# A change to a kernel

A Trainium2 kernel in raw Bass. Each change is traced through the code before it is run; then its result is given, and at the end why.

## The inputs

From the reference program:

~~~python
D_MODEL = 1024
BATCH = 1
SEQ = 1024
DEPTH = 1
N_MEM = 256
HEAD_DIM = 64
N_DIL_HEADS = 8
N_FOX_HEADS = 8
DIL_WIDTH = N_DIL_HEADS * HEAD_DIM
FOX_WIDTH = N_FOX_HEADS * HEAD_DIM
MIX_WIDTH = DIL_WIDTH + FOX_WIDTH
IN_WIDTH = 3 * DIL_WIDTH + 3 * FOX_WIDTH + N_FOX_HEADS
DIL_CONFIGS = ((128, 1), (512, 4), (2048, 16))
BLOCK = 128
N_XATTN_HEADS = 4
XATTN_HEAD_DIM = D_MODEL // N_XATTN_HEADS
D_FF = 4 * D_MODEL
EPS = 1e-6
NEG = -1e30
kernel_name = "hybrid_dilated_fox_block"
_drawn_inputs = setup_inputs
def setup_inputs(seed: int = 0) -> dict:
    key = jax.random.key(seed)
    ks = jax.random.split(key, 16)
    f32 = jnp.float32
    def w(k, shape):
        return jax.random.normal(k, shape, f32) * shape[0] ** -0.5
    def gain(k):
        return 1.0 + 0.05 * jax.random.normal(k, (D_MODEL,), f32)
    return {
        "x": jax.random.normal(ks[0], (BATCH, SEQ, D_MODEL), f32),
        "mem": jax.random.normal(ks[1], (BATCH, N_MEM, D_MODEL), f32),
        "g_mix": gain(ks[2]),
        "w_in": w(ks[3], (D_MODEL, IN_WIDTH)),
        "b_forget": 0.1 * jax.random.normal(ks[4], (N_FOX_HEADS,), f32),
        "w_out": w(ks[5], (MIX_WIDTH, D_MODEL)),
        "g_xattn": gain(ks[6]),
        "g_mem": gain(ks[7]),
        "w_xq": w(ks[8], (D_MODEL, N_XATTN_HEADS * XATTN_HEAD_DIM)),
        "w_xk": w(ks[9], (D_MODEL, N_XATTN_HEADS * XATTN_HEAD_DIM)),
        "w_xv": w(ks[10], (D_MODEL, N_XATTN_HEADS * XATTN_HEAD_DIM)),
        "w_xo": w(ks[11], (N_XATTN_HEADS * XATTN_HEAD_DIM, D_MODEL)),
        "g_mlp": gain(ks[12]),
        "w_up": w(ks[13], (D_MODEL, D_FF)),
        "w_down": w(ks[14], (D_FF, D_MODEL)),
        "g_final": gain(ks[15]),
    }
def setup_inputs(seed=0):
    import zlib
    import numpy as np
    out = dict(_drawn_inputs(seed))
    spreads = {}
    factors = {'b_forget': 2.707, 'g_xattn': 8.0, 'g_mem': 7.854, 'g_mlp': 6.335}
    for name, (base, spread) in spreads.items():
        noise = np.random.default_rng([zlib.crc32(name.encode()), seed]).standard_normal(out[name].shape)
        drawn = base * np.exp(spread * noise) if base else spread * noise
        out[name] = __import__('jax').numpy.asarray(drawn.astype(out[name].dtype))
    for name, factor in factors.items():
        out[name] = (out[name] * factor).astype(out[name].dtype)
    return out
~~~

## The kernel

This version passes the check below. Parts that the changes do not touch are left out, as marked.

~~~python
import math
from contextlib import ExitStack
import numpy as np
import concourse.bass as bass
from concourse import mybir
P = 128
T = 1024
D = 1024
KT = D // P
TT = T // P
HALF = 512
N_MEM = 256
MT = N_MEM // P
HEAD = 64
PAIRS = 8
STEPS = 16
# ... lines 17 to 24 left out
V_, Q_, K_, GATE_ = range(4)
PAIR_TILES = ((V_, 0), (V_, 1), (Q_, 0), (K_, 0), (Q_, 1), (K_, 1))
FIRST_TILES = ((V_, 0), (Q_, 0), (K_, 0), (GATE_, 0), (GATE_, 1), (V_, 1), (Q_, 1), (K_, 1))
PRODUCTS = 3 * KT
KEY_BLOCKS = (1, 2, 3, 8, 1, 8, 2, 7, 4, 7, 3, 6, 4, 6, 5, 5)
STEP = tuple((KEY_BLOCKS[:u].count(n), n - 1) for u, n in enumerate(KEY_BLOCKS))
S_BLOCKS = 11
def gaps():
    room = []
    for u in range(STEPS):
        n, n1 = KEY_BLOCKS[u], KEY_BLOCKS[(u + 1) % STEPS]
        first = 1.0 + 0.15 * n
        room += [first, max(0.2, 2.3 + 0.18 * n1 - 0.07 * n - first)]
    return room
def pair_steps(has_next):
    room = gaps()
    total = PRODUCTS * len(PAIR_TILES) if has_next else 0
    order = []
    done = early = 0
    complete = None
    for u in range(STEPS):
        if u + 1 < STEPS or has_next:
            order.append(("QK", u + 1))
        order.append(("T", u))
        if u in VT_STEPS and has_next:
            order.append(("VT", VT_STEPS.index(u)))
        if u == 0:
            order.append(("last", len(PAIR_TILES) - 1))
        if complete is not None:
            order.append(("tile", complete))
            complete = None
        for part in range(2):
            upto = round(total * sum(room[:2 * u + part + 1]) / sum(room))
            while done < upto:
                j, r0 = divmod(done, PRODUCTS)
                r1 = min(PRODUCTS, r0 + upto - done)
                order.append(("G", j, r0, r1))
                if r1 == PRODUCTS:
                    complete = j
                done += r1 - r0
            if not has_next:
                if u in Y_STEPS:
                    order.append(("Y", 2 * Y_STEPS.index(u) + part))
                elif u > Y_STEPS[-1] and part == 0:
                    upto = round(EARLY_PRODUCTS * (u - Y_STEPS[-1]) / (STEPS - 1 - Y_STEPS[-1]))
                    while early < upto:
                        t, r0 = divmod(early, Y_PRODUCTS)
# ... lines 72 to 79 stand in the diff
           ("T", 2), ("O", 0, 0), ("N", 4), ("S", 5),
           ("T", 3), ("O", 0, 1), ("N", 5), ("S", 6),
           ("T", 4), ("O", 1, 0), ("N", 6), ("S", 7),
           ("T", 5), ("O", 1, 1), ("N", 7),
           ("T", 6), ("O", 2, 0), ("T", 7), ("O", 2, 1), ("O", 3, 0), ("O", 3, 1)]
Q_LAST = ((0, 0), (1, 0), (0, 1), (1, 1))
Y_STEPS = (1, 2, 3, 4, 5, 6, 7, 8)
Y_PRODUCTS = 3 * (PAIRS - 1)
EARLY_PRODUCTS = 2 * Y_PRODUCTS - 4
VT_STEPS = (8, 10)
def hybrid_layer(nc, x, mem, g_mix, w_in, b_forget, w_out, g_xattn, g_mem, w_xq, w_xk, w_xv, w_xo,
                 g_mlp, w_up, w_down, g_final, ident_c, masks_c, bias_c, out):
    f32, f32r = mybir.dt.float32, mybir.dt.float32r
    ALU, ACT, AX = mybir.AluOpType, mybir.ActivationFunctionType, mybir.AxisListType
    x_t = x[0].rearrange("(t p) d -> t p d", p=P)
    out_t = out[0].rearrange("(t p) d -> t p d", p=P)
    mem_t = mem[0].rearrange("(t p) d -> t p d", p=P)
    def k_rows(w):
        return w.rearrange("(k p) n -> p k n", p=P)
    w_in_k, w_out_k, w_xq_k, w_xk_k, w_xv_k, w_xo_k, w_up_k = map(
        k_rows, (w_in, w_out, w_xq, w_xk, w_xv, w_xo, w_up))
    op_rows = nc.dram_tensor("op_rows", (D_FF // 256, 7, 2, P, HALF), f32).ap()
    bias_rows = nc.dram_tensor("bias_rows", (2 * PAIRS, 8, T), f32).ap()
    base = 16 * KB + 448
    def at(name, shape, dt, kb):
        return nc.alloc_sbuf_tensor_at(name, shape, dt, offset=base + int(kb * KB))
    act_hi = at("act_hi", [P, KT, T], f32r, 0)
    act_lo = at("act_lo", [P, KT, T], f32r, 32)
    X = at("X", [P, TT, D], f32, 64)
    ident = at("ident", [P, P], f32, 96)
    row_max = at("row_max", [P, 2], f32, 96.5)
    row_sum = at("row_sum", [P, 2], f32, 96.5625)
    sum_sq = at("sum_sq", [P, 2], f32, 96.625)
    var = at("var", [P, 2], f32, 96.6875)
    std = at("std", [P, 2], f32, 96.75)
    rstd0 = at("rstd0", [P, 2], f32, 96.8125)
    newt = at("newt", [P, 2, 2], f32, 96.875)
    rstd = at("rstd", [P, 2], f32, 96.9375)
    x_max = at("x_max", [P, 3, X_HEADS], f32, 97)
    x_neg = at("x_neg", [P, 3, X_HEADS], f32, 97.0625)
    x_sum = at("x_sum", [P, 3, X_HEADS], f32, 97.125)
    x_inv = at("x_inv", [P, 3, X_HEADS], f32, 97.1875)
    b_col = at("b_col", [8, 1], f32, 97.25)
    row_inv = at("row_inv", [P, 2], f32, 97.3125)
    slot_kb = [98, 106, 114, 134, 142, 150, 158, 166]
    w_hi = [at(f"w_hi{i}", [P, 1024], f32r, kb) for i, kb in enumerate(slot_kb)]
    w_lo = [at(f"w_lo{i}", [P, 1024], f32r, kb + 4) for i, kb in enumerate(slot_kb)]
    raw = [at(f"raw{i}", [P, 1024], f32, 122 + 4 * i) for i in range(2)]
    sets = [[134 + 32 * a + 16 * h for h in range(2)] for a in range(2)]
    qhl = [[at(f"qhl{a}{h}", [P, T], f32r, sets[a][h]) for h in range(2)] for a in range(2)]
    khh = [[at(f"khh{a}{h}", [P, T], f32r, sets[a][h] + 4) for h in range(2)] for a in range(2)]
    qb_ = [[at(f"qb{a}{h}", [HEAD + 4, T], f32r, sets[a][h] + 8) for h in range(2)] for a in range(2)]
    klb = [[at(f"klb{a}{h}", [HEAD + 4, T], f32r, sets[a][h] + 12) for h in range(2)] for a in range(2)]
# ... lines 133 to 139 stand in the diff
    raw_first = [at(f"raw_first{i}", [P, 1024], f32, 198 + 4 * i) for i in range(2)]
    gate_raw = at("gate_raw", [P, 1024], f32, 178)
    gate_hi = at("gate_hi", [P, 1024], f32r, 182)
    gate_lo = at("gate_lo", [P, 1024], f32r, 186)
    gate_z = at("gate_z", [8, T], f32, 190)
    gate_e = at("gate_e", [8, T], f32, 194)
    cum = at("cum", [8, T], f32, 202)
    cum_hi = at("cum_hi", [8, T], f32r, 166)
    cum_lo = at("cum_lo", [8, T], f32r, 170)
    a_hn = [at(f"a_hn{i}", [P, D], f32, 166 + 4 * i) for i in range(2)]
    a_gain = at("a_gain", [P, D], f32, 174)
    c_hn = [at(f"c_hn{i}", [P, D], f32, 174 + 4 * i) for i in range(2)]
    c_gain = at("c_gain", [P, D], f32, 182)
    x_hn = [at(f"x_hn{i}", [P, D], f32, kb) for i, kb in enumerate((186, 202))]
    x_gain = at("x_gain", [P, D], f32, 198)
    m_gain = at("m_gain", [P, D], f32, 186)
    m_in = at("m_in", [P, D], f32, 130)
    mT_hi = at("mT_hi", [P, KT, N_MEM], f32r, 190)
    mT_lo = at("mT_lo", [P, KT, N_MEM], f32r, 198)
    kx = at("kx", [P, KT, N_MEM], f32, 150)
    vx = at("vx", [P, MT, D], f32, 98)
    vxT = at("vxT", [P, 2, N_MEM], f32, 130)
    qx = at("qx", [P, KT, T], f32, 158)
    Sx = [at(f"Sx{i}", [P, X_HEADS, N_MEM], f32, kb) for i, kb in enumerate((106, 110, 130))]
    pTx = [at(f"pTx{i}", [P, 2 * X_HEADS, 2 * P], f32, 190 + 8 * i) for i in range(2)]
    a_sq = [at(f"a_sq{j}", [P, HALF], f32, 98 + 2 * j) for j in range(4)]
    a_sum = [at(f"a_sum{j}", [P, HALF], f32, 150 + 2 * j) for j in range(4)]
    a_hi = [at(f"a_hi{i}", [P, HALF], f32r, 158 + 4 * i) for i in range(7)]
    a_lo = [at(f"a_lo{i}", [P, HALF], f32r, 160 + 4 * i) for i in range(7)]
    early, late = slice(0, HALF), slice(HALF, T)
    def quarter_at(name, dt, kb):
        return at(name, [P, 4, HALF], dt, kb)[:]
    act_late = at("act_late", [P, KT, T], f32, 32)
    B11, B21 = quarter_at("qB11", f32, 186), quarter_at("qB21", f32, 122)
    B12, B22 = act_late[:, 0:4, late], act_late[:, 4:8, late]
    SB, shared = quarter_at("qSB", f32, 98), quarter_at("shared", f32, 194)
    opA = [(act_hi[:, 0:4, early], act_hi[:, 4:8, early]), (act_lo[:, 0:4, early], act_lo[:, 4:8, early]),
           (act_hi[:, 0:4, late], act_hi[:, 4:8, late])]
    opB = [(quarter_at(f"opB{i}_hi", f32r, kb), quarter_at(f"opB{i}_lo", f32r, kb + 8)) for i, kb in enumerate((134, 106))]
    f_hn = [at(f"f_hn{i}", [P, D], f32, 150 + 4 * i) for i in range(4)]
    f_gain = at("f_gain", [P, D], f32, 130)
    f_sq = at("f_sq", [P, D], f32, 166)
    with ExitStack() as ctx:
        def sem(name):
            return ctx.enter_context(nc.semaphore(name))
        psS = [ctx.enter_context(nc.psum_tensor(f"psS{i}", [P, 1024], f32)) for i in range(2)]
        psG = [ctx.enter_context(nc.psum_tensor(f"psG{i}", [P, HALF], f32)) for i in range(2)]
        psO = ctx.enter_context(nc.psum_tensor("psO", [P, 2, HALF], f32))
        psX = [psS[0][:], psS[1][:], psO[:].rearrange("p a n -> p (a n)")]
# ... lines 189 to 219 left out
        max_done = sem("max_done")
        exp_done = sem("exp_done")
        inv_done = sem("inv_done")
        tr_done = sem("tr_done")
        pT_done = sem("pT_done")
        pv_done = sem("pv_done")
        o_out = sem("o_out")
# ... lines 227 to 263 left out
        def S_of(u):
            n = KEY_BLOCKS[u % STEPS]
# ... lines 266 to 269 left out
        SPLIT_AT = {("T", 2): 1, ("PV", 6): 2, ("PV", 13): 3}
# ... lines 271 to 279 left out
        LAST_COL = (PAIRS - 1) * P
# ... lines 281 to 304 left out
        DOWN_GROUPS = D_FF // T
# ... lines 306 to 310 left out
        def sums_count(g, name):
            order = ("T1", "T2", "T3", "T4") if g == DOWN_GROUPS - 1 else ("T1", "T2", "T4", "T3")
            return 4 * g + order.index(name) + 1
# ... lines 314 to 316 left out
        def part_bank(n, s):
            low = (psS[0][:, 0:HALF], psS[0][:, HALF:T], psS[1][:, 0:HALF], psS[1][:, HALF:T])
            high = (psG[0][:], psG[1][:], psO[:, 0, :], psO[:, 1, :])
# ... lines 320 to 322 left out
        def y_part(e):
            if e < 2 * TT:
                t, part = divmod(e, 2)
                n = 4 - part
                return psG[part][:, 0:n * P].rearrange("p (k t) -> p k t", t=P), slice(4 * part, 4 * part + n), slice(t * P, (t + 1) * P)
            i = e - 2 * TT
            return psS[i][:, 0:HALF], PAIRS - 1, slice(i * HALF, (i + 1) * HALF)
# ... lines 330 to 334 left out
        def _(sp):
# ... lines 336 to 343 left out
            def bias(heads, par):
                for h, head in enumerate(heads):
                    for side, dst in ((0, qb_), (1, klb)):
                        rows4 = bias_rows[bass.ds(head, 1), 4 * side:4 * side + 4, :].rearrange("o r n -> (o r) n")
                        sp.dma_start(dst[par][h][HEAD:HEAD + 4, :].bitcast(f32), rows4).then_inc(bias_loaded[par], 16)
# ... lines 349 to 368 left out
            for i in range(2):
                cols_i = slice(MASK_COL + i * P, MASK_COL + (i + 1) * P)
# ... lines 371 to 399 left out
            def out_block(m):
                if m == 4:
                    sp.wait_ge(pv_done, PAIRS * STEPS)
# ... lines 403 to 440 left out
            def op_load(n):
                g, kind = part_kind(n)
                i = OPS.index(DOWN[kind][0])
                sp.wait_ge(op_stored[i], 32 * 4 * (g + 1))
                for part in range(2):
                    src = op_rows[4 * g:4 * g + 4, i, part, :, :].rearrange("k p n -> p k n")
                    sp.dma_start(opA[n % 3][part].bitcast(f32), src).then_inc(op_loaded[n % 3], 16)
# ... lines 448 to 462 left out
            for n in range(N_PARTS - 3):
# ... lines 464 to 466 left out
                if g + 1 < DOWN_GROUPS:
# ... lines 468 to 471 left out
                    elif pos == 3:
# ... lines 473 to 476 left out
                    elif pos == 4:
# ... lines 478 to 485 left out
        def _(pool):
            with pool.Fori(0, QUADS) as q:
                for i in range(7):
                    pool.wait_ge(a_lo_done, q * 7 + (i + 1))
                    for part, src in enumerate((a_hi[i], a_lo[i])):
                        dst = op_rows[bass.ds(q, 1), i, part, :, :].rearrange("o p n -> (o p) n")
                        pool.dma_start(dst, src[:].bitcast(f32)).then_inc(op_stored[i], 16)
        @block.tensor
        def _(pe):
            def split_products(dst, parts, last_inc=None):
                n = len(parts)
                for k, (sh, sl, mh, ml) in enumerate(parts):
                    nc.tensor.matmul(dst, sh, mh, start=(k == 0), stop=False)
                    nc.tensor.matmul(dst, sh, ml, start=False, stop=False)
                    mm = nc.tensor.matmul(dst, sl, mh, start=False, stop=(k == n - 1))
                return mm
            def col_block(slot_hi, slot_lo, k):
                return slot_hi[:, k * P:(k + 1) * P], slot_lo[:, k * P:(k + 1) * P]
            def proj(j, chunk, half, r0, r1, slots):
                for r in range(r0, r1):
                    k, part = divmod(r, 3)
# ... lines 507 to 509 left out
                    a, b = ((hi, mh), (hi, ml), (lo, mh))[part]
                    mm = nc.tensor.matmul(psG[j % 2][:], a, b, start=(r == 0), stop=(r == 23))
                    if r == 23:
                        mm.then_inc(tile_done, 1)
            def scores(par, h, qb, u):
                n = (qb + 1) * P
                rows_q = slice(qb * P, (qb + 1) * P)
                for c in range(0, n, HALF):
                    dst = psS[u % 2][:, c:min(n, c + HALF)]
                    keys = slice(c, min(n, c + HALF))
                    nc.tensor.matmul(dst, qhl[par][h][:, rows_q], khh[par][h][:, keys], start=True, stop=False)
                    mm = nc.tensor.matmul(dst, qb_[par][h][:, rows_q], klb[par][h][:, keys], start=False, stop=True)
                mm.then_inc(qk_done, 1)
            def v_transposes(i, region):
                for b in range(4):
                    c = (4 * i + b) * P
                    mm = nc.tensor.transpose(psS[region][:, HALF + b * P:HALF + (b + 1) * P], vT[:, c:c + P], ident[:])
                mm.then_inc(vt_done, 1)
            def norm_tr(n, src):
# ... lines 529 to 531 left out
                for k in range(KT):
                    mm = nc.tensor.transpose(psS[n % 2][:, k * P:(k + 1) * P], src[:, k * P:(k + 1) * P], ident[:])
                mm.then_inc(n_tr, 1)
# ... lines 535 to 537 left out
            def first_tile(part):
                tok = slice(part * 256, (part + 1) * 256)
                mm = split_products(psG[0][:, tok], [(*col_block(w_hi[0], w_lo[0], k), act_hi[:, k, tok], act_lo[:, k, tok]) for k in range(KT)])
                if part:
                    mm.then_inc(tile_done, 1)
# ... lines 543 to 570 left out
            def out_product(t, r):
                k, part = divmod(r, 3)
                tok, cs = slice(t * P, (t + 1) * P), slice((k % 2) * HALF, (k % 2 + 1) * HALF)
                hi, lo = w_hi[OUT_SLOTS[k // 2]][:, cs], w_lo[OUT_SLOTS[k // 2]][:, cs]
                a, b = ((act_hi, hi), (act_hi, lo), (act_lo, hi))[part]
# ... lines 576 to 583 left out
            def pair_pe(p, par, has_next):
                for ev in pair_steps(has_next):
                    kind, u = ev[0], ev[1]
                    h, qb = STEP[u % STEPS]
                    if kind == "T":
                        pe.wait_ge(exp_done, p * 16 + (u + 1))
                        for b in range(qb + 1):
                            mm = nc.tensor.transpose(psS[u % 2][:, b * P:(b + 1) * P], S_of(u)[:, b * P:(b + 1) * P], ident[:])
                        mm.then_inc(tr_done, 1)
                    elif kind == "QK":
                        if u >= 2:
                            pe.wait_ge(pT_done, p * 16 + (u - 1))
                        if u == STEPS:
                            pe.wait_ge(tile_out, body_tile(p, 3))
                            pe.wait_ge(bias_loaded[1 - par], bias_count(p, par))
                            scores(1 - par, 0, 0, u)
                        else:
                            if u == 3:
                                pe.wait_ge(tile_out, body_tile(p, -1))
                                pe.wait_ge(vt_out, p * 2 + 2)
                            elif u == 14 and has_next:
                                pe.wait_ge(vt_out, p * 2 + 4)
                            scores(par, h, qb, u)
                    elif kind == "Y":
                        t, part = divmod(u, 2)
                        if u == 0:
                            pe.wait_ge(o_out, p * 16)
                            pe.wait_ge(tile_out, body_tile(p, -1))
                        if u >= 2:
                            pe.wait_ge(y_lo, u - 1)
                        for b in range(4 - part):
                            k = 4 * part + b
                            mm = nc.tensor.transpose(psG[part][:, b * P:(b + 1) * P], X[:, t, k * P:(k + 1) * P], ident[:])
                        mm.then_inc(yt_done, 1)
                    elif kind == "P":
                        early_products(*ev[1:])
                    elif kind == "VT":
                        if u == 0:
                            pe.wait_ge(tile_out, body_tile(p, 1))
                        else:
                            pe.wait_ge(vt_out, p * 2 + 3)
                        v_transposes(u, 0)
                    elif kind == "G":
                        j, r0, r1 = ev[1:]
                        chunk, half = PAIR_TILES[j]
                        if r0 == 0:
                            pe.wait_ge(tile_out, body_tile(p, j - 2))
                            if half == 0:
                                pe.wait_ge(lo_done, p * 3 + (3 + chunk + 1))
                        slot = pair_slot(par, chunk)
                        proj(j, 0, half, r0, r1, [(w_hi[slot], w_lo[slot])])
                    elif kind == "PV":
                        if u == 0:
                            pe.wait_ge(vt_out, p * 2 + 2)
                        pe.wait_ge(pT_done, p * 16 + (u + 1))
# ... lines 639 to 645 stand in the diff
                if isinstance(p, int):
                    return 64 * ((p + 1) // 2 + 1)
                return (p + (2 + par)) * 32
            with pe.Fori(0, 3) as it:
                for par in range(2):
                    pair_pe(it * 2 + par, par, True)
            pair_pe(6, 0, True)
            pair_pe(7, 1, False)
            def token_tile(psum, t, slots4):
                parts = []
                for k in range(KT):
                    i = slots4[k // 2]
                    cs = slice((k % 2) * HALF, (k % 2 + 1) * HALF)
                    tok = slice(t * P, (t + 1) * P)
                    parts.append((act_hi[:, k, tok], act_lo[:, k, tok], w_hi[i][:, cs], w_lo[i][:, cs]))
                return split_products(psum[:], parts)
            def residual_product(g0, block0, w_slots, n0, hn, halves, before):
                for half in halves:
                    for t in range(TT):
                        g = g0 + half * TT + t
                        before(half, t)
                        if t == 0:
                            pe.wait_ge(lo_done, B_BLOCKS + block0 + 4 * half + 4)
                        pe.wait_ge(tile_out, g - 1)
                        token_tile(psG[g % 2], t, w_slots[4 * half:4 * half + 4]).then_inc(tile_done, 1)
                        if half and t >= 2:
                            norm_tr(n0 + t - 2, hn[(n0 + t) % 2])
            def last_y_transposes(i):
                pe.wait_ge(o_out, PAIRS * STEPS - (3, 0)[i])
                pe.wait_ge(pT_done, PAIRS * STEPS - 1 + i)
                for b in range(4):
                    mm = nc.tensor.transpose(psS[i][:, b * P:(b + 1) * P], X[:, 4 * i + b, LAST_COL:D], ident[:])
                mm.then_inc(yt_done, 1)
            last_y_transposes(0)
            early_products(1, EARLY_PRODUCTS - Y_PRODUCTS, Y_PRODUCTS)
            last_y_transposes(1)
            for t in range(TT):
                if t == 0:
                    pe.wait_ge(y_lo, 2 * TT + 1)
                if t == TT // 2:
                    pe.wait_ge(y_lo, Y_PARTS)
                if t >= 2:
                    pe.wait_ge(tile_out, G_OUT + t - 1)
                for r in range(Y_PRODUCTS if t < 2 else 0, PRODUCTS):
                    mm = out_product(t, r)
                mm.then_inc(tile_done, 1)
            def before_out(half, t):
                if t == 1:
# ... lines 694 to 709 left out
            def xv_step(c, i, last):
# ... lines 711 to 716 left out
                for b in range(MT):
                    mm = nc.tensor.transpose(psO[:, i, b * P:(b + 1) * P], vxT[:, i, b * P:(b + 1) * P], ident[:])
                mm.then_inc(tile_done, 1)
# ... lines 720 to 728 left out
            def q_tile(i, half, bank):
                tok = slice(half * HALF, (half + 1) * HALF)
# ... lines 731 to 742 left out
            def x_scores(t):
# ... lines 744 to 749 left out
                for h in range(X_HEADS):
                    for c in range(2):
                        mm = nc.tensor.matmul(psX[t % 3][:, h * N_MEM:(h + 1) * N_MEM], qx[:, 2 * h + c, t * P:(t + 1) * P],
                                              kx[:, 2 * h + c, :], start=(c == 0), stop=(c == 1))
                mm.then_inc(sx_done, 1)
            def x_transposes(t):
                pe.wait_ge(sx_norm, t + 1)
                for b in range(2 * X_HEADS):
                    h, c = divmod(b, 2)
                    mm = nc.tensor.transpose(psX[t % 3][:, b * P:(b + 1) * P], Sx[t % 3][:, h, c * P:(c + 1) * P], ident[:])
                mm.then_inc(sx_tr, 1)
            def x_outputs(q, part):
                pe.wait_ge(sx_pT, 2 * q + 2)
                for h in (2 * part, 2 * part + 1):
                    g = G_PV + X_HEADS * q + h
                    pe.wait_ge(tile_out, g - 1)
                    for jj in range(2):
                        j = 2 * h + jj
                        for c in range(MT):
                            mm = nc.tensor.matmul(psG[g % 2][:, jj * 256:(jj + 1) * 256], vx[:, c, j * P:(j + 1) * P],
                                                  pTx[q % 2][:, 2 * h + c, :], start=(c == 0), stop=(c == MT - 1))
                    mm.then_inc(tile_done, 1)
            for ev in X_STEPS:
                if ev[0] == "S":
                    x_scores(ev[1])
                elif ev[0] == "T":
                    x_transposes(ev[1])
                elif ev[0] == "O":
                    x_outputs(*ev[1:])
                elif ev[0] == "Q":
# ... lines 780 to 782 left out
            def up_quad(q, par, first=False):
                for j in range(4):
# ... lines 785 to 794 left out
                    tok = slice(half * HALF, (half + 1) * HALF)
# ... lines 796 to 804 left out
            def down_part(n):
# ... lines 806 to 808 left out
                for s in range(4):
                    if n >= 2:
                        pe.wait_ge(part_out, 4 * (n - 2) + s + 1)
                    elif n == 1 and s < 2:
                        pe.wait_ge(up_out, 4 * QUADS)
                    tok = slice(s * P, (s + 1) * P)
                    for k in range(4):
                        for r, (a, b) in enumerate(((0, 0), (0, 1), (1, 0))):
                            mm = nc.tensor.matmul(part_bank(n, s), a_op[a][:, k, tok], b_op[b][:, k, :],
                                                  start=(k == 0 and r == 0), stop=(k == 3 and r == 2))
                    mm.then_inc(part_done, 1)
# ... lines 820 to 822 left out
        def _(act):
            def split_hi(dst, src, sem_, *waits):
                for s_, v in waits:
                    act.wait_ge(s_, v)
                nc.scalar.activation(dst, src, ACT.Copy).then_inc(sem_, 1)
            def sq(n, src, *waits, squares=psO[:].rearrange("p a n -> p (a n)")):
# ... lines 829 to 833 left out
            def root(n):
                i = slice(n % 2, n % 2 + 1)
                act.wait_ge(n_var, n + 1)
                nc.scalar.activation(std[:, i], var[:, i], ACT.Sqrt).then_inc(n_std, 1)
            def norm_hi(n, dst):
                act.wait_ge(n_tr, n + 1)
                nc.scalar.activation(dst, psS[n % 2][:].rearrange("p (k t) -> p k t", t=P), ACT.Copy).then_inc(n_hi, 1)
# ... lines 841 to 848 left out
                if t >= 2:
                    norm_hi(t - 2, act_tile(t - 2))
                if t == 3:
                    split_hi(w_hi[0][:], raw[0][:], hi_done, (rawB, 16))
                if t in (5, 6):
                    i = t - 5
                    split_hi((w_hi[1], first_k[0])[i][:], raw_first[i][:], hi_done, (raw_first_loaded[i], 16))
            split_hi(gate_hi[:], gate_raw[:], gate_hi_done, (gate_loaded, 16))
            def qk_hi_out(j, chunk, half, a):
                tok = slice(half * HALF, (half + 1) * HALF)
                for h in range(2):
                    src = psG[j % 2][h * HEAD:(h + 1) * HEAD, :]
                    places = (qhl[a][h][0:HEAD, tok], qb_[a][h][0:HEAD, tok]) if chunk == Q_ else \
                             (khh[a][h][0:HEAD, tok], khh[a][h][HEAD:P, tok])
                    for dst in places:
                        e = nc.scalar.activation(dst, src, ACT.Copy, scale=1.0 / math.sqrt(HEAD) if chunk == Q_ else 1.0)
                e.then_inc(qk_hi, 1)
            for j, (chunk, half) in enumerate(FIRST_TILES):
                if chunk in (Q_, K_) and j < PRO_TILES - 1:
                    act.wait_ge(tile_done, j + 1)
                    qk_hi_out(j, chunk, half, 0)
                if chunk == V_ and half == 1:
                    act.wait_ge(tile_out, 5)
                    nc.scalar.activation(gate_e[:], gate_z[:], ACT.Abs).then_inc(gate_act, 1)
                    act.wait_ge(gate_act, 1)
                    nc.scalar.activation(gate_e[:], gate_e[:], ACT.Exp, scale=-1.0).then_inc(gate_act, 1)
                    act.wait_ge(gate_act, 2)
                    nc.scalar.activation(gate_e[:], gate_e[:], ACT.Ln, bias=1.0).then_inc(gate_act, 1)
                if chunk == Q_ and half == 1:
                    split_hi(w_hi[1][:], raw[0][:], hi_done, (rawB, 32))
            def exp_step(u, value):
                act.wait_ge(max_done, value)
                nc.scalar.activation(S_of(u), S_of(u), ACT.Exp, bias=row_max[:, u % 2:u % 2 + 1], scale=-1.0,
                                     accum_out=row_sum[:, u % 2:u % 2 + 1]).then_inc(exp_done, 1)
            exp_step(0, 1)
            def block_hi(m, slot, value=None, i=None):
                if m is not None:
                    i, n = raw_of(m)
                    value = 16 * n
                act.wait_ge(rawC[i], value)
                nc.scalar.activation(w_hi[slot][:], raw[i][:], ACT.Copy).then_inc(hi_done, 1)
            def y_hi_out(e):
                act.wait_ge(yt_done, e + 1)
                src, k, tok = y_part(e)
                nc.scalar.activation(act_hi[:, k, tok], src, ACT.Copy).then_inc(y_hi, 1)
            def pair_act(p, par, has_next, splits):
                for ev in pair_steps(has_next):
                    kind, u = ev[0], ev[1]
# ... lines 897 to 903 stand in the diff
                            m = OUT_STEPS.index(u)
                            block_hi(C_OUT + m, OUT_SLOTS[m])
                    elif kind == "Y":
                        y_hi_out(u)
                    elif kind == "last":
                        act.wait_ge(tile_done, body_tile(p, -1))
                        qk_hi_out(LAST, *PAIR_TILES[LAST], par)
                    elif kind == "tile" and PAIR_TILES[u][0] != V_ and u != LAST:
                        act.wait_ge(cum_stored, 64)
                        act.wait_ge(tile_done, body_tile(p, u))
                        qk_hi_out(u, *PAIR_TILES[u], 1 - par)
                    ahead = SPLIT_AT.get((kind, u))
                    if ahead and has_next and (splits or ahead < 3):
                        act.wait_ge(tile_done, body_tile(p, {1: -1, 2: 1, 3: 4}[ahead]))
                        split_hi(w_hi[pair_slot(par, ahead)][:], raw[0][:], hi_done, (rawB, p * 48 + 16 * (ahead + 2)))
            with act.Fori(0, 3) as it:
                for par in range(2):
                    pair_act(it * 2 + par, par, True, True)
            pair_act(6, 0, True, False)
            pair_act(7, 1, False, False)
            for e in (2 * TT, 2 * TT + 1):
                y_hi_out(e)
            for m in range(4, 8):
                block_hi(C_OUT + m, OUT_SLOTS[m])
            sq(N_M, m_in[:], (m_loaded[0], 16))
            root(N_M)
            sq(N_M + 1, m_in[:], (m_loaded[1], 16))
            root(N_M + 1)
            for t in range(MT):
                norm_hi(N_M + t, mT_hi[:, :, t * P:(t + 1) * P])
            def residual_norm_act(g0, n0, extra, tiles=TT):
                for t in range(TT):
                    n = n0 + t
                    if t < tiles:
                        sq(n, X[:, t, :], (tile_out, g0 + TT + t + 1))
                        root(n)
                    if t >= 2:
                        norm_hi(n - 2, act_tile(t - 2))
                    extra(t)
            def last_norm_his(n0):
                for t in (TT - 2, TT - 1):
                    norm_hi(n0 + t, act_tile(t))
            def extra_c(t):
                if t in (2, 3):
                    block_hi(C_XK + t - 2, X_SLOTS[t - 2])
            residual_norm_act(G_OUT, N_C, extra_c, TT - 1)
            def xk_his(c):
                for i in range(2):
# ... lines 952 to 975 left out
            def x_pT(t):
# ... lines 977 to 981 left out
                nc.scalar.activation(pTx[q % 2][:, :, o:o + P], psX[t % 3].rearrange("p (b t) -> p b t", t=P), ACT.Copy).then_inc(sx_pT, 1)
            def x_out(q, part):
                for h in (2 * part, 2 * part + 1):
                    g = G_PV + X_HEADS * q + h
                    act.wait_ge(tile_done, g + 1)
                    nc.scalar.activation(act_hi[:, 2 * h:2 * h + 2, q * 256:(q + 1) * 256],
                                         psG[g % 2][:].rearrange("p (j t) -> p j t", j=2), ACT.Copy).then_inc(hi_out, 1)
            for ev in X_STEPS:
                if ev[0] == "S":
                    x_exp(ev[1])
                elif ev[0] == "T":
                    x_pT(ev[1])
                elif ev[0] == "O":
                    x_out(*ev[1:])
                elif ev[0] == "Q":
# ... lines 997 to 1009 left out
            def op_hi_out(n):
                g, kind = part_kind(n)
                name = DOWN[kind][1]
# ... lines 1013 to 1020 left out
                nc.scalar.activation(opB[n % 2][0], b_source(g, name), ACT.Copy).then_inc(op_hi, 1)
            def a_hi_out(q, name, first):
# ... lines 1023 to 1026 left out
                nc.scalar.activation(a_hi[i][:], a_tile(name)[:], ACT.Copy).then_inc(a_hi_done, 1)
# ... lines 1028 to 1054 left out
            for n in range(N_PARTS):
                if n + 1 < N_PARTS:
                    op_hi_out(n + 1)
                if n % 7 == 0:
                    g = n // 7
                    for s in range(4):
# ... lines 1061 to 1063 left out
                        nc.scalar.activation(shared[:, s, :], part_bank(n, s), ACT.Copy).then_inc(shared_set, 1)
# ... lines 1065 to 1069 left out
        def _(dve):
            def lo_part(dst, src, hi, sem_):
                nc.vector.tensor_tensor(dst, src, hi.bitcast(f32), ALU.subtract).then_inc(sem_, 1)
            def norm_var(n):
                i = slice(n % 2, n % 2 + 1)
                dve.wait_ge(n_sq, n + 1)
                nc.vector.tensor_scalar(var[:, i], sum_sq[:, i], 1.0 / D, EPS, ALU.mult, ALU.add).then_inc(n_var, 1)
            def norm_scale(n, src, dst, gain_t, *waits):
                i = slice(n % 2, n % 2 + 1)
# ... lines 1079 to 1090 left out
            def norm_lo(n, dst_lo, dst_hi):
                dve.wait_ge(n_hi, n + 1)
                lo_part(dst_lo, psS[n % 2][:].rearrange("p (k t) -> p k t", t=P), dst_hi, n_lo)
# ... lines 1094 to 1101 left out
            def tile_rest(j, chunk, half, a, hi_count):
                tok = slice(half * HALF, (half + 1) * HALF)
                if chunk == V_:
                    nc.vector.tensor_copy(vT[:, tok], psG[j % 2][:]).then_inc(tile_out, 1)
                else:
                    dve.wait_ge(qk_hi, hi_count)
                    for h in range(2):
                        src = psG[j % 2][h * HEAD:(h + 1) * HEAD, :]
                        if chunk == Q_:
                            e = nc.vector.scalar_tensor_tensor(qhl[a][h][HEAD:P, tok], src, 1.0 / math.sqrt(HEAD),
                                                               qhl[a][h][0:HEAD, tok].bitcast(f32), ALU.mult, ALU.subtract)
                        else:
                            e = nc.vector.tensor_tensor(klb[a][h][0:HEAD, tok], src, khh[a][h][0:HEAD, tok].bitcast(f32),
# ... lines 1115 to 1139 left out
            def v_out(i, a, region):
                nc.vector.tensor_copy(V[a][:, 4 * i:4 * i + 4, :],
                                      psS[region][:, HALF:2 * HALF].rearrange("p (b d) -> p b d", d=P)).then_inc(vt_out, 1)
# ... lines 1143 to 1149 left out
                if chunk == GATE_:
                    nc.vector.tensor_scalar(gate_z[:, half * HALF:(half + 1) * HALF], psG[j % 2][0:8, :], b_col[:], None,
                                            ALU.add).then_inc(tile_out, 1)
                else:
                    tile_rest(j, chunk, half, 0, {1: 1, 2: 2, 6: 3, 7: 4}.get(j))
                if j == 6:
                    block_lo(3, 1, raw[0])
                if j == 5:
                    dve.wait_ge(gate_act, 1)
                    nc.vector.tensor_scalar(gate_z[:], gate_z[:], -1.0, 0.0, ALU.mult, ALU.max).then_inc(gate_dve, 1)
                    dve.wait_ge(gate_dve, 1)
                    dve.wait_ge(gate_act, 3)
                    nc.vector.tensor_tensor(gate_z[:], gate_z[:], gate_e[:], ALU.add).then_inc(gate_dve, 1)
                    dve.wait_ge(gate_dve, 2)
                    nc.vector.tensor_tensor_scan(cum[:], gate_z[:], gate_z[:], 0.0, ALU.add, ALU.bypass).then_inc(gate_dve, 1)
                    dve.wait_ge(gate_dve, 3)
                    nc.vector.tensor_copy(cum_hi[:], cum[:]).then_inc(gate_dve, 1)
                    dve.wait_ge(gate_dve, 4)
                    nc.vector.tensor_tensor(cum_lo[:], cum[:], cum_hi[:].bitcast(f32), ALU.subtract).then_inc(gate_dve, 1)
                    dve.wait_ge(gate_dve, 5)
                    nc.vector.tensor_scalar(gate_z[:], cum_hi[:].bitcast(f32), -1.0, None, ALU.mult).then_inc(gate_dve, 1)
                    nc.vector.tensor_scalar(gate_e[:], cum_lo[:].bitcast(f32), -1.0, None, ALU.mult).then_inc(gate_dve, 1)
            def blocks(a):
                return a.rearrange("p (b k) -> p b k", k=P)
            def max_step(u, value, col):
                n = KEY_BLOCKS[u % STEPS]
                dve.wait_ge(qk_done, value)
                dve.sem_inc(max_gate, 1)
                rows = blocks(last_mask[:])[:, TT - n:TT, :] if col is None else X[:, TT - n:TT, col:col + P]
                nc.vector.tensor_tensor_reduce(out=blocks(S_of(u)), in0=blocks(psS[u % 2][:, 0:n * P]), in1=rows, scale=-1.0,
                                               scalar=3.0e38, op0=ALU.add, op1=ALU.min,
                                               accum_out=row_max[:, u % 2:u % 2 + 1]).then_inc(max_done, 1)
            for i in range(2):
                dve.wait_ge(vt_done, i + 1)
                v_out(i, 0, i)
            dve.wait_ge(mask_loaded, 32)
            max_step(0, 1, MASK_COL)
            def y_split(e):
                dve.wait_ge(y_hi, e + 1)
                src, k, tok = y_part(e)
                lo_part(act_lo[:, k, tok], src, act_hi[:, k, tok], y_lo)
            def mask_col(p):
                return MASK_COL + p // 4 * P
            def pair_dve(p, par, has_next, splits, col, next_col):
                if not has_next:
                    dve.wait_ge(last_mask_loaded, 16)
                for ev in pair_steps(has_next):
                    kind, u = ev[0], ev[1]
# ... lines 1198 to 1207 stand in the diff
                        nc.vector.tensor_scalar(dst, psO[:, u % 2, 0:HEAD], row_inv[:, i], None,
                                                ALU.mult).then_inc(o_out, 1)
                    elif kind == "tile":
                        chunk, half = PAIR_TILES[u]
                        dve.wait_ge(tile_done, body_tile(p, u))
                        if chunk != V_:
                            dve.wait_ge(cum_stored, 64)
                        if u != LAST:
                            tile_rest(u, chunk, half, 1 - par, p * 4 + (4 + QK_COUNT.get(u, 0)))
                    elif kind == "Y":
                        y_split(u)
                    elif kind == "last":
                        dve.wait_ge(tile_done, body_tile(p, -1))
                        tile_rest(LAST, *PAIR_TILES[LAST], par, p * 4 + 4)
                    elif kind == "VT":
                        dve.wait_ge(vt_done, p * 2 + (u + 3))
                        v_out(u, 1 - par, 0)
                    elif kind == "T" and not has_next and u in OUT_STEPS:
                        m = OUT_STEPS.index(u)
                        later_lo(C_OUT + m, OUT_SLOTS[m])
                    ahead = SPLIT_AT.get((kind, u))
                    if ahead and has_next and (splits or ahead < 3):
                        block_lo(p * 3 + (3 + ahead), pair_slot(par, ahead), raw[0])
            for p in range(PAIRS - 1):
                pair_dve(p, p % 2, True, p < PAIRS - 2, mask_col(p), mask_col(min(p + 1, PAIRS - 2)))
            pair_dve(PAIRS - 1, 1, False, False, None, None)
            def add_residual(g, t, half):
                dve.wait_ge(tile_done, g + 1)
                cs = slice(half * HALF, (half + 1) * HALF)
                nc.vector.tensor_tensor(X[:, t, cs], X[:, t, cs], psG[g % 2][:], ALU.add).then_inc(tile_out, 1)
            for e in (2 * TT, 2 * TT + 1):
                y_split(e)
            for t in range(1, TT):
                dve.wait_ge(x_loaded[t - 1], 32)
                add_residual(G_OUT + t - 1, t - 1, 0)
                if t in (2, 3, 4, 5):
                    later_lo(C_OUT + 2 + t, OUT_SLOTS[2 + t])
                if t == 6:
                    norm_var(N_M)
                    norm_scale(N_M, m_in[:], c_hn[0], m_gain, (gain_loaded[2], 16))
            dve.wait_ge(x_loaded[TT - 1], 32)
            add_residual(G_OUT + TT - 1, TT - 1, 0)
            norm_var(N_M + 1)
            norm_scale(N_M + 1, m_in[:], c_hn[1], m_gain, (gain_loaded[2], 16))
            for t in range(MT):
                norm_lo(N_M + t, mT_lo[:, :, t * P:(t + 1) * P], mT_hi[:, :, t * P:(t + 1) * P])
            def residual_norm_dve(g0, n0, hn, gain_t, gain_sem, extra, tiles=TT):
# ... lines 1255 to 1286 left out
            def xv_out(c, i, last):
# ... lines 1288 to 1292 left out
                nc.vector.tensor_copy(vx[:, :, bass.ds(c * 256 + i * P, P)],
                                      psO[:, i, 0:N_MEM].rearrange("p (b d) -> p b d", d=P)).then_inc(tile_out, 1)
# ... lines 1295 to 1326 left out
            def x_out_lo(q, part):
                for h in (2 * part, 2 * part + 1):
                    g = G_PV + X_HEADS * q + h
                    dve.wait_ge(hi_out, X_HEADS * q + h + 1)
                    tok = slice(q * 256, (q + 1) * 256)
                    lo_part(act_lo[:, 2 * h:2 * h + 2, tok], psG[g % 2][:].rearrange("p (j t) -> p j t", j=2),
                            act_hi[:, 2 * h:2 * h + 2, tok], tile_out)
            for ev in X_STEPS:
                if ev[0] == "S":
                    x_row_max(ev[1])
                elif ev[0] == "N":
                    x_normalise(ev[1])
                elif ev[0] == "O":
                    x_out_lo(*ev[1:])
                elif ev[0] == "Q":
# ... lines 1342 to 1354 left out
            def op_lo_out(n):
                hi, lo = opB[n % 2]
                dve.wait_ge(op_hi, n + 1)
                g, kind = part_kind(n)
                nc.vector.tensor_tensor(lo, b_source(g, DOWN[kind][1]), hi.bitcast(f32), ALU.subtract).then_inc(op_done, 1)
            def sum_out(g, name):
# ... lines 1361 to 1369 left out
                elif name == "T2":
# ... lines 1371 to 1373 left out
                elif name == "T4":
# ... lines 1375 to 1482 left out
def kernel(**inputs):
# ... lines 1484 to 1487 left out
    for name in _INS:
        a = np.ascontiguousarray(inputs[name])
        arrays[f"in_{name}_dram"] = a
        args.append(nc.dram_tensor(f"in_{name}_dram", a.shape, mybir.dt.from_np(a.dtype), kind="ExternalInput").ap())
    for name, a in _shape_constants().items():
        arrays[f"const_{name}_dram"] = a
        args.append(nc.dram_tensor(f"const_{name}_dram", a.shape, mybir.dt.from_np(a.dtype), kind="ExternalInput").ap())
    args.append(nc.dram_tensor("out_0_dram", (1, T, D), mybir.dt.float32, kind="ExternalOutput").ap())
# ... lines 1496 to 1498 left out
~~~

## The check

Each version is built for the chip and then run in the instruction-level simulator with its race detector on. The run must end, and the outputs must be finite and agree with the reference within bounds. A version can fail by a data race, a semaphore race, a deadlock, NaN or inf, wrong values, a read of memory that it has not written, or a refusal by the build. The simulator fills memory that was never written with NaN and refuses most reads of bytes that still belong to an earlier tile. The race detector takes semaphore waits and drains, with what follows from them, as order. Queue order serves between TensorE's matmuls and transposes, except in the row-tile case below; on another engine it does not order a compute instruction's write after an earlier compute instruction's read, whatever the distance. It also counts as data races, when nothing orders them, two engines on one PSUM bank and 32-partition quadrant, reads included; two matmuls from different row tiles of one tiling mode into one bank and quadrant; and two Pool instructions in which different Q7 cores both read or both write the same 16 partitions, the cores being counted from each operand's start partition. A wait on an engine's compute instruction covers its earlier compute instructions. Most reads of SBUF or PSUM bytes last written under another tensor's name are refused, padding included.

## Change 1, to the kernel above

~~~diff
--- before.py
+++ after.py
@@ -72,8 +72,9 @@
                         r1 = min(Y_PRODUCTS, r0 + upto - early)
                         order.append(("P", t, r0, r1))
                         early += r1 - r0
-            if part == 0:
-                order.append(("PV", u))
+            if part == 0 and u:
+                order.append(("PV", u - 1))
+    order.append(("PV", STEPS - 1))
     return order
 X_STEPS = [("S", 0), ("S", 1), ("N", 0), ("S", 2), ("N", 1), ("Q",), ("N", 2),
            ("T", 0), ("T", 1), ("S", 3), ("S", 4), ("N", 3),
@@ -133,7 +134,7 @@
     V = [at(f"V{a}", [P, TT, P], f32, kb) for a, kb in enumerate((198, 118))]
     vT = at("vT", [P, T], f32, 114)
     S = at("S", [P, S_BLOCKS * P], f32, 202)
-    pT = at("pT", [P, T], f32, 126)
+    pT = [at(f"pT{i}", [P, T], f32, 126 + 4 * i) for i in range(2)]
     last_mask = at("last_mask", [P, T], f32, 98)
     MASK_COL = D - 2 * P
     first_k = (at("first_k_hi", [P, 1024], f32r, 118), at("first_k_lo", [P, 1024], f32r, 126))
@@ -639,7 +640,7 @@
                         if u >= 2:
                             pe.wait_ge(o_out, p * 16 + (u - 1))
                         for b in range(qb + 1):
-                            mm = nc.tensor.matmul(psO[:, u % 2, 0:HEAD], pT[:, b * P:(b + 1) * P],
+                            mm = nc.tensor.matmul(psO[:, u % 2, 0:HEAD], pT[u % 2][:, b * P:(b + 1) * P],
                                                   V[par][:, b, h * HEAD:(h + 1) * HEAD], start=(b == 0), stop=(b == qb))
                         mm.then_inc(pv_done, 1)
             def bias_count(p, par):
@@ -897,7 +898,7 @@
                     if kind == "T":
                         n = KEY_BLOCKS[u] * P
                         act.wait_ge(tr_done, p * 16 + (u + 1))
-                        nc.scalar.activation(pT[:, 0:n], psS[u % 2][:, 0:n], ACT.Copy).then_inc(pT_done, 1)
+                        nc.scalar.activation(pT[u % 2][:, 0:n], psS[u % 2][:, 0:n], ACT.Copy).then_inc(pT_done, 1)
                         if u + 1 < STEPS or has_next:
                             exp_step(u + 1, p * 16 + (u + 2))
                         if not has_next and u in OUT_STEPS:
@@ -1198,10 +1199,14 @@
                     h, qb = STEP[u % STEPS]
                     if kind == "QK":
                         max_step(u, p * 16 + (u + 1), next_col if u == STEPS else col)
-                    elif kind == "PV":
+                    if kind == "T":
                         i = slice(u % 2, u % 2 + 1)
                         dve.wait_ge(exp_done, p * 16 + (u + 1))
+                        if p * 16 + u >= 2:
+                            dve.wait_ge(o_out, p * 16 + u - 1)
                         nc.vector.reciprocal(row_inv[:, i], row_sum[:, i]).then_inc(inv_done, 1)
+                    if kind == "PV":
+                        i = slice(u % 2, u % 2 + 1)
                         dve.wait_ge(inv_done, p * 16 + (u + 1))
                         dve.wait_ge(pv_done, p * 16 + (u + 1))
                         dst = X[:, qb, bass.ds(p * P + h * HEAD, HEAD)]
~~~

### Trace

1. The hunks in order.
- `pair_steps`: PV of step u-1 now follows part 0 of step u, and `("PV", 15)` closes the pair. PE, ACT and DVE all walk this list.
- `pT` becomes two 4 KB tiles, at 126 and 130 KB.
- PE: the PV matmul reads `pT[u % 2]`.
- ACT: the copy out of `psS` writes `pT[u % 2]`.
- DVE: the reciprocal moves from PV to T and gains an `o_out` wait. The normalise stays at PV. Touched: `row_sum`, `row_inv`, `inv_done`, `pv_done`, `psO`.

2. List order by hand. Step 0: QK1, T0, last, G, G. Step 1: QK2, T1, G, PV0, G. Step 15: QK16 (if there is a next pair), T15, G, PV14, G; then PV15. Sixteen PVs per pair remain, so the `pv_done`, `o_out` and `inv_done` totals per pair stay 16.

3. Does ACT overwrite `pT[u%2]` while PV(u-2) reads it? The copy at u waits `tr_done, p * 16 + (u + 1)`, raised by T(u). PV(u-2) stands in step u-1, ahead of T(u) on PE. For u=2, PV0 is in step 1 and T2 in step 2. For u=0 of the next pair, PV14 and PV15 precede its T0. A wait on a PE instruction covers the earlier ones, so the overwrite is ordered. In the other direction PV(u) waits `pT_done, p * 16 + (u + 1)`.

4. Is `psO` safe at the pair boundary, where PV0 and PV1 have no `o_out` wait? The old order had o_out(14) ahead of `max_step(16)` on DVE; now it comes after it, so that chain is gone. The new PV0 follows T1 on PE. T1 waits `exp_done, p * 16 + 2`, exp(1) waits `max_done` of `max_step(1)`, and that instruction follows PV14 and PV15 of the previous pair on DVE. Both old reads of `psO` are complete before PV0 writes. For u >= 2, `pe.wait_ge(o_out, p * 16 + (u - 1))` covers o_out(u-2), which used the same bank. The two halves are separate 2 KiB banks, so PV(u) and the normalise of u-1 do not collide.

5. Is `row_sum` overwritten before the reciprocal? Exp(u+2) needs `max_step(u+2)`, which DVE issues in step u+1, after the reciprocal of step u. At the boundary, exp(16) needs max_step(16) in step 15, after the reciprocal of 14; exp(1) of the next pair needs max_step(1), after the reciprocal of 15. The reciprocal itself waits `exp_done, p * 16 + (u + 1)`.

6. `row_inv`: the reciprocal of u overwrites what the normalise of u-2 reads, on one engine, so queue order is not enough. The added `dve.wait_ge(o_out, p * 16 + u - 1)` asks for steps up to u-2. PV(u-2) was issued in DVE step u-1, so it can be met: u=2 asks p*16+1, and PV0 ran in step 1; u=0 of pair 1 asks 15, already issued. At PV(u-1), `inv_done` p*16+u covers the right reciprocal. All these increments come from one queue.

7. DVE control flow: the chain is now `if QK`, `if T`, `if PV / elif tile ... elif T and not has_next`. A T event still reaches `later_lo` in the last chain. The `SPLIT_AT` lookup is outside it, and `h, qb` come from the event's own u, so `X[:, qb, ...]` is indexed by the delayed step.

8. `SPLIT_AT` keys `("PV", 6)` and `("PV", 13)` move to steps 7 and 14. Could PE wait on `lo_done` before issuing the PV6 that DVE needs first? The K weights are split there, and `("G", 3, 0, ...)` waits `lo_done, p * 3 + 6`. It starts at product 72 of 144. The step totals are 2.59, 2.70, 3.53, 2.40, 3.67, 2.40, 3.42, 2.53, 3.28, 2.35, 3.17, 2.60, 3.10, 2.78, 2.85, 2.13, summing to 45.50. At part 0 of step 7 the sum is 20.71 + 2.05 = 22.76, and 144*22.76/45.50 = 72.03, which rounds to 72. Part 0 therefore ends exactly with tile 2, PV6 follows, and G(3,0) comes in part 1. One product more would have closed a cycle; as it stands none forms.

9. The split at PV6 also waits for tile 1. It ends at product 48 (sum 15.17, step 5), and its tile event is in step 6. For PV13, `ahead` 3 waits tile 4, product 120 (sum 37.92, step 13); its tile event in step 14 comes before PV13 in all lists. The next user is the next pair's G(0,0), with `lo_done` (p+1)*3+4 = p*3+7, after PE has issued PV13. The order of splits 1, 2, 3 is unchanged.

10. The remaining cycles between PE and DVE. PE's PV(u-1) in step u needs o_out(u-3), issued by DVE in step u-2. DVE's PV(u-1) needs PE's PV(u-1), whose `pT_done` p*16+u comes from step u-1 on ACT. QK(u+1) waits only for pT copies up to u-1. VT and tile events precede PV in DVE's step, so G's `tile_out` waits do not depend on a later PV. Nothing closes into a loop.

11. The last pair. Y0 waits `o_out, p * 16` = 112; DVE has done PV15 of pair 6 at that pair's end. `last_y_transposes(0)` wants 125, steps up to 12, which is the last with qb 3; later steps use qb 5, 4, 4. The second wants 128. ACT's later squares in `psO` follow `y_hi_out(17)`, whose transposes waited for all 128 normalises. X columns 896 on are mask data until pair 7. Its first write waits `pv_done`, which chains through exp to `max_step(16)`, the last mask read there.

12. Does anything else live at 130 to 134 KB during the pairs? `raw[1]` and `first_k_lo` end at 130, `V[1]` at 122, and set 0 starts at 134. `vxT`, `Sx[2]` and `f_gain` are used after attention. `m_in` is at exactly 130: ACT reads it after `block_hi` 4 to 7. Its load is on SP in left-out lines. SP's `out_block` has `if m == 4: sp.wait_ge(pv_done, PAIRS * STEPS)`, and a load issued behind that wait is ordered after every read of `pT[1]`. A load issued ahead of it would race. The printed lines do not show which, so no fault can be based on it.

13. Operands: `pT[1]` is an f32 SBUF tile like `pT[0]`, written by ACT before the PE read under the same name. `PV[0]` of a pair has n=1 and the copy has n=1 blocks, so no unwritten columns are read.

14. Weighing: buffers, banks, statistics and wait values all close on printed lines. The riskiest new access is `pT[1]` at 130 KB beside `m_in`; the nearest closing line is SP's `pv_done` wait at `m == 4`, with the exact position of the load unseen. The boundary write of `psO` closes through T1's `exp_done` wait. The forecast is a pass, with a data race on `m_in` the main remaining risk.

Verdict before the run: it passes the check (chance of passing: 70 in 100).

### Result

The version passed the check. It also gave the right result on a Trainium2 chip.

## Why change 1 passed

A near version failed with a data race:

~~~text
RaceCondition: Single-core race (core 0)
WRITE(row_sum_54) without proper synchronization with prior op READ(row_sum_54) which is DVE instruction #91, but this WRITE is only synchronized with DVE instructions through #90.
Prior Instruction I-8085 : DVE Reciprocal wait:S[exp_done]>=1 out=[dt.float32@row_inv_66_set:[[2, 128], [1, 1]]] in=[dt.float32@row_sum_54_set:[[2, 128], [1, 1]]]  update:S[inv_done]++1
[cut]
~~~

From that version to this one:

~~~diff
--- before.py
+++ after.py
@@ -1200,8 +1200,12 @@
                     if kind == "QK":
                         max_step(u, p * 16 + (u + 1), next_col if u == STEPS else col)
-                    elif kind == "PV":
+                    if kind == "T":
                         i = slice(u % 2, u % 2 + 1)
                         dve.wait_ge(exp_done, p * 16 + (u + 1))
+                        if p * 16 + u >= 2:
+                            dve.wait_ge(o_out, p * 16 + u - 1)
                         nc.vector.reciprocal(row_inv[:, i], row_sum[:, i]).then_inc(inv_done, 1)
+                    if kind == "PV":
+                        i = slice(u % 2, u % 2 + 1)
                         dve.wait_ge(inv_done, p * 16 + (u + 1))
                         dve.wait_ge(pv_done, p * 16 + (u + 1))
~~~

Delaying PV(u) to step u+1 endangers `row_sum`. It has two columns, and `exp_step` for u+2 overwrites the column that the reciprocal of u reads. ACT is held there only by `act.wait_ge(max_done, value)`, and a wait on a DVE instruction covers only that instruction and earlier ones; the check states this rule.

In the near version the reciprocal sat under `PV`. DVE then issued `max_step(2)` in step 1 before the reciprocal of step 0. The message shows that reciprocal, with `wait:S[exp_done]>=1`, as DVE #91, while the write is synchronized only through #90. The write is not named. It is likely the `accum_out` of the exp of step 2, with #90 likely `max_step(2)`.

This version puts the reciprocal under `if kind == "T":`, in step u, ahead of `max_step(u+2)` in step u+1, so `max_done` covers it. Before the change, PV stood in step u, which gave the same order.

The move needs a second guard. Within a pair, `max_step(u)` now precedes the normalise of u-2, so `exp_done` no longer orders that read of `row_inv` before the reciprocal's write. `dve.wait_ge(o_out, p * 16 + u - 1)` does. A version without that wait alone: not run.

The trace in hindsight. Step 5 decided it: it places the reciprocal of u before the `max_step(u+2)` that lets the next exp run. Step 6 closes `row_inv` correctly. One step has a false phrase: step 10, "QK(u+1) waits only for pT copies up to u-1". QK3 also waits on `tile_out` and `vt_out`, QK14 on `vt_out`, QK16 on `tile_out` and `bias_loaded`. The `tile_out` and `vt_out` events come from earlier DVE work, so no cycle follows from them. Step 8's 72.03 recounts exactly. Step 12 left the load of `m_in` open because its lines are left out; step 14 carried the doubt. The pass settles it for this program's simulated run, and the chip run gave the right result.

To carry over. When a step is delayed in a software pipeline, check each two-column buffer it reads: the read must itself be, or on the same engine be issued before, the compute instruction whose semaphore releases the next writer, unless another wait or a drain orders the two. If the read is moved back to achieve this, recheck the buffer it writes.
